# A change to a kernel

A Trainium2 kernel in raw Bass. Each change is traced through the code before it is run; then its result is given, and at the end why.

## The inputs

From the reference program:

~~~python
D_MODEL = 1024
BATCH = 1
SEQ = 256
DEPTH = 1
MIX_WIDTH = D_MODEL
RWKV_WIDTH = MIX_WIDTH // 2
POOL_WIDTH = MIX_WIDTH - RWKV_WIDTH
HEAD_SIZE = 64
N_HEADS = RWKV_WIDTH // HEAD_SIZE
D_DECAY_LORA = max(32, int(round(1.8 * RWKV_WIDTH ** 0.5 / 32)) * 32)
D_AAA_LORA = max(32, int(round(1.8 * RWKV_WIDTH ** 0.5 / 32)) * 32)
D_GATE_LORA = max(32, int(round(0.6 * RWKV_WIDTH ** 0.8 / 32)) * 32)
POOL_WINDOWS = (2, 4, 8, 16)
N_POOL_GROUPS = len(POOL_WINDOWS)
POOL_GROUP = POOL_WIDTH // N_POOL_GROUPS
D_FF = 256 * ((8 * D_MODEL // 3 + 255) // 256)
SPLIT_SIZES = (RWKV_WIDTH, RWKV_WIDTH, RWKV_WIDTH, D_DECAY_LORA, D_AAA_LORA, D_GATE_LORA, POOL_WIDTH)
RWKV_COLS = sum(SPLIT_SIZES[:6])
IN_COLS = sum(SPLIT_SIZES)
RMS_EPS = 1e-6
GN_EPS = 64e-5
L2_EPS = 1e-12
MIX_WIDTH_2 = D_MODEL
HEAD_DIM = 64
SWA_Q_HEADS = 8
SWA_KV_HEADS = 2
SWA_GROUP = SWA_Q_HEADS // SWA_KV_HEADS
WINDOW = 128
BLOCK = 128
DIFF_HEADS = 4
DIFF_VDIM = 2 * HEAD_DIM
Q_BLOCK = 128
def setup_inputs(seed=0):
    out = dict(first_inputs(seed))
    for name, value in second_inputs(seed + 1).items():
        if name != "x":
            out[name + "_2"] = value
    return out
def setup_inputs(seed=0):
    import zlib
    import numpy as np
    out = dict(_drawn_inputs(seed))
    spreads = {}
    factors = {'w_lora_up': 5.965,
     'a0': 3.165,
     'ln_b': 2.758,
     'g_mix_2': 3.094,
     'sinks_2': 8.0,
     'g_diff_2': 5.406,
     'g_cross_2': 8.0,
     'g_mem_2': 8.0,
     'g_mlp_2': 9.703,
     'g_final_2': 7.953}
    for name, (base, spread) in spreads.items():
        noise = np.random.default_rng([zlib.crc32(name.encode()), seed]).standard_normal(out[name].shape)
        drawn = base * np.exp(spread * noise) if base else spread * noise
        out[name] = __import__('jax').numpy.asarray(drawn.astype(out[name].dtype))
    for name, factor in factors.items():
        out[name] = (out[name] * factor).astype(out[name].dtype)
    return out
~~~

## The kernel

This version passes the check below. Parts that the changes do not touch are left out, as marked.

~~~python
import math
from contextlib import ExitStack
import numpy as np
import concourse.bass as bass
from concourse import mybir
F32 = mybir.dt.float32
F32R = mybir.dt.float32r
I32 = mybir.dt.int32
ALU = mybir.AluOpType
ACT = mybir.ActivationFunctionType
AX_X = mybir.AxisListType.X
P = 128
D = 1024
T = 256
# ... lines 15 to 17 left out
NF = RW // P
# ... lines 19 to 25 left out
PAD = max(WINDOWS)
# ... lines 27 to 57 left out
                  ("ln_w", 4), ("ln_b", 4), ("pool_scale", 4), ("mu_shift", 13), ("mu_tail", 1), ("g_diff_2", 1)):
    VEC_ROWS[_name] = _at
    _at += _n
N_VEC = _at
# ... lines 62 to 68 stand in the diff
    _at += _n
N_CONST = _at
N_FIRST = CONST_COLS["swap32"][0]
def constants():
    c = np.zeros((P, N_CONST), np.float32)
    def put(name, value):
        a, n = CONST_COLS[name]
        c[:, a:a + n] = value
    i, j = np.arange(P)[:, None], np.arange(P)[None, :]
    put("ident", i == j)
    put("swap32", j == (i ^ 32))
    put("swap64", j == (i ^ 64))
# ... lines 81 to 92 stand in the diff
    put("invc", np.concatenate([1.0 / np.minimum(t1, w) for w in WINDOWS])[None])
    put("freq", (np.float32(10000.0) ** (-(2 * (np.arange(P) % 32)).astype(np.float32) / np.float32(64)))[:, None])
    put("sign", np.where(np.arange(P) % 64 < 32, -1.0, 1.0)[:, None])
    q = np.arange(2 * NF)
    put("heads", np.concatenate([q[None] == 2 * f + i // 64 for f in range(NF)], 1))
    put("spread", np.concatenate([i == 2 * f + j // 64 for f in range(NF)], 1))
    put("eps", RMS_EPS)
    put("eps_group", GN_EPS)
    put("eps_block", NORM_EPS)
    return c
def build(nc, t, out):
    ctx = ExitStack()
    with ctx:
# ... lines 106 to 113 left out
        CON = sb("CON", [P, N_CONST])
# ... lines 115 to 120 left out
        arena = sb("arena", [P, AN])
        PS = [ctx.enter_context(nc.psum_tensor(f"ps{i}", [P, 512], F32)) for i in range(8)]
        def ar(off, *shape):
            n = int(np.prod(shape))
            assert off + n <= AN, (off, shape)
            v = arena[:, off:off + n]
            if len(shape) == 2:
                v = v.rearrange("p (a b) -> p a b", a=shape[0])
            return v
        def con(name, rows=P):
            a, n = CONST_COLS[name]
            return CON[0:rows, a:a + n]
# ... lines 133 to 135 left out
        ident = con("ident")
# ... lines 137 to 153 left out
        SQ = IP
        YO = PV
        GV = ar(1024 * 9, NF, P)
        MB = 12 * 1024
# ... lines 158 to 164 stand in the diff
            return YZ[f // 2][:, 4 * (f % 2) + m, :]
        MX = ar(MB + 512 * 6, NF, T)
        DP = ar(MB + 512 * 14, NF, T)
        EX = MB + 512 * 16
# ... lines 169 to 185 left out
        def heads(f):
            a = CONST_COLS["heads"][0] + 8 * f
            return CON[:, a:a + 8]
        def spread(f):
            a = CONST_COLS["spread"][0] + P * f
            return CON[0:8, a:a + P]
# ... lines 192 to 201 left out
        def each(cols):
            return cols.rearrange("p (a b) -> p a b", b=1).broadcast_to([P, cols.shape[-1], P])
        def window(g, first=0, last=PAD + T):
            return PB[g % 2][:, g - g % 2:g - g % 2 + 1, first:last]
# ... lines 206 to 237 left out
        def sems(names):
            return [ctx.enter_context(nc.semaphore(n)) for n in names.split()]
        unit_used, quarter_used, hi_ready, lo_ready = \
            sems("unit_used quarter_used hi_ready lo_ready")
        const_in, table_in, rows_zero, rows_in, first_in, warm_set, mem_in, small_in, gain_in, pos_in = \
            sems("const_in table_in rows_zero rows_in first_in warm_set mem_in small_in gain_in pos_in")
        out_done, = sems("out_done")
        vec_tp, vec_ready, ss, rms, xn, tp, xt_hi = \
            sems("vec_tp vec_ready ss rms xn tp xt_hi")
        xt_ready, x_upd, rrb_mm, rrb_ready, fac_ready = \
            sems("xt_ready x_upd rrb_mm rrb_ready fac_ready")
        g_low, g_raw, g_sum, silu, u_low, u_sum, h_val, h_hi, h_ready = \
            sems("g_low g_raw g_sum silu u_low u_sum h_val h_hi h_ready")
        r_low, r_sum, r_hi, r_ready = \
            sems("r_low r_sum r_hi r_ready")
        w_zero, w_low, w_sum, w_scaled, w_lerp, w_mix, lora_act, lora_mm, sw_done, sa_done = \
            sems("w_zero w_low w_sum w_scaled w_lerp w_mix lora_act lora_mm sw_done sa_done")
        sg_done, sq_ready, ssq_mm, ec_ready, dec_done, kk_ready, bp_ready = \
# ... lines 256 to 263 stand in the diff
            sems("mean_mm gd_ready var_mm gn_inv gn_mm gn_std bias_ready gain_ready y_val y_hi yt_ready")
        pooled, pool_mm, pool_hi = \
            sems("pooled pool_mm pool_hi")
        rope_arg, rope_tab, lam_arg, lam_exp, q_low, q_sum, rope_mm, rope_done = \
            sems("rope_arg rope_tab lam_arg lam_exp q_low q_sum rope_mm rope_done")
        vt_mm, vt_ev, sc_mm, sc_sum, sc_max, sc_exp, p_ready, pt_mm = \
            sems("vt_mm vt_ev sc_mm sc_sum sc_max sc_exp p_ready pt_mm")
        pt_ev, pv_mm, o_hi, rec_ready, cp_ready, od_ss, od_std, od_norm, odt_mm = \
            sems("pt_ev pv_mm o_hi rec_ready cp_ready od_ss od_std od_norm odt_mm")
        c_low, c_sum, ct_mm, ct_ev = \
            sems("c_low c_sum ct_mm ct_ev")
        own_dve, = sems("own_dve")
# ... lines 276 to 278 left out
        def bc(ap, n):
            return ap.rearrange("p (a b) -> p a b", a=1).broadcast_to([P, n, ap.shape[-1]])
# ... lines 281 to 296 left out
                 [[(j, m, kb) for m in range(2) for kb in range(2)] for j in (6, 8)] + \
                 [[(10, m, 0) for m in range(4)]]
        W_BANKS, Q_BANKS, C_BANKS = (4, 5, 2, 3), (4, 5, 0, 1), (4, 5, 6, 7)
        N_MIXED = NF + NT
# ... lines 301 to 306 stand in the diff
        @block.sync
        def _(sp):
            def load(n, dn, src):
                if n >= RAW:
# ... lines 311 to 315 left out
            def cols(name, lo=None):
                v = t[name][0].rearrange("(c p) n -> p c n", p=P)
                return v[:, :, lo:lo + P] if lo is not None else v
            def rows(name):
                return t[name][0].rearrange("(j p) n -> p j n", p=P)
            sp.dma_start(CON[:, 0:N_FIRST], t["consts"][:, 0:N_FIRST]).then_inc(const_in, 16)
# ... lines 322 to 326 left out
            def load_ffn(b, pre, first):
                g, u, d = pre + "_w_gate", pre + "_w_up", pre + "_w_down"
                for n, src in ((0, cols(g, 0)), (1, cols(u, 0)), (2, cols(g, P))):
                    if not first:
                        load(b + n, 0, src)
                with sp.Fori(0, 10) as i:
                    for k in range(2):
                        for m in range(3):
# ... lines 335 to 337 left out
                            elif m == 1:
                                src = rows(d)[:, bass.ds(i * 2 + k, 1), :]
# ... lines 340 to 343 left out
                load(b + 64, 0, rows(d)[:, 20:21, :])
                load(b + 65, 0, rows(d)[:, 21:22, :])
            load_ffn(B_FFN1, "ffn1", True)
            for i, c in enumerate(WIN_COLS):
                load(B_WIN + i, 0, cols("w_in", c))
            for i, c in enumerate((4, 5, 6, 7, 0, 1, 2, 3)):
                load(B_WOUT + i, 0, rows("w_out")[:, c:c + 1, :])
            load_ffn(B_FFN2, "ffn2", False)
            sp.wait_ge(x_upd, 4 * 2)
            sp.dma_start(GFIN, t["final_norm"].rearrange("(a n) -> a n", a=1).broadcast_to([P,
                D])).then_inc(gain_in, 16)
            sp.dma_start(MEMX, t["mem_2"][0].rearrange("(a p) n -> p a n", p=P)).then_inc(mem_in, 16)
            sp.dma_start(POSI.bitcast(I32), t["positions_2"].broadcast_to([P, T])).then_inc(pos_in, 16)
            for k, name in enumerate(("lambda_q1_2", "lambda_k1_2", "lambda_q2_2", "lambda_k2_2")):
                sp.dma_start(LAMV[:, k, :], t[name].broadcast_to([P, 64])).then_inc(pos_in, 16)
            sp.dma_start(SNK, t["sinks_2"].broadcast_to([P, 8])).then_inc(pos_in, 16)
# ... lines 360 to 363 left out
            for c in range(KC):
                load(B_WOUT2 + c, 0, rows("w_out_2")[:, c:c + 1, :])
            for i in range(KC):
                load(B_CQ + i, 0, cols("w_cq_2", i * P))
            for c in range(KC):
                load(B_CO + c, 0, rows("w_co_2")[:, c:c + 1, :])
            load(B_MLP, 0, cols("w_up_2", 0))
            up, down = cols("w_up_2"), rows("w_down_2")
# ... lines 372 to 379 left out
            sp.dma_start(GFIN, t["g_final_2"].rearrange("(a n) -> a n", a=1).broadcast_to([P,
# ... lines 381 to 386 left out
        def _(pe):
            def mm(o, st, mv, start=True, stop=True):
                return pe.matmul(o, st, mv, start=start, stop=stop, skip_group_check=True)
            def a_unit(n, dn, bank, after=None):
                pe.wait_ge(lo_ready, n + 1 + dn)
                s = n % RING
                for c in range(KC):
                    if after and c % 2 == 0:
                        pe.wait_ge(xt_ready, 4 * NTP[after] + c // 2 + 1)
                    cs = slice(c * P, (c + 1) * P)
# ... lines 397 to 451 left out
            def ffn(b, f):
# ... lines 453 to 470 left out
                if f == 0:
# ... lines 472 to 474 left out
                    pe.transpose(PS[7][:, KC:N_VEC], ROWS[0:N_VEC - KC, :],
                                 ident[0:N_VEC - KC, 0:N_VEC - KC]).then_inc(vec_tp, 1)
# ... lines 477 to 481 left out
            def mix():
                def lora(f):
                    fs = slice(f * P, (f + 1) * P)
# ... lines 485 to 494 left out
                for i in range(N_WIN):
# ... lines 496 to 510 left out
                    if i == 14:
# ... lines 512 to 516 left out
                        for k in range(2):
                            mm(PS[6 + k][:, :], con("blk"), DP[:, 2 * k:2 * k + 2, :]).then_inc(bp_mm, 1)
                def products(f, terms, done):
                    for k, (a, b) in enumerate(terms):
                        for c in range(NT):
                            cs, m = slice(c * P, (c + 1) * P), 2 * k + c
                            for hh, hp in enumerate((TOP, BOTTOM)):
# ... lines 524 to 527 left out
                for c in range(NT):
                    for f in range(NF):
                        last = pe.transpose(PS[2 + c][:, f * P:(f + 1) * P], PV[:, f, c * P:(c + 1) * P], ident)
# ... lines 531 to 533 left out
                products(0, lk, lk_mm)
                products(2, lk, lk_mm)
                pe.wait_ge(bon_done, 1)
                for k, src in enumerate((AA, K2)):
                    for f in range(NF):
                        last = pe.transpose(PS[6 + k][:, f * P:(f + 1) * P], src[:, f, 0:P], ident)
                    last.then_inc(tok_mm, 1)
                pe.wait_ge(tok_ev, 2)
                products(1, lk, lk_mm)
                pe.wait_ge(tok_ev, 4)
                products(3, lk, lk_mm)
                def first(n):
# ... lines 546 to 565 stand in the diff
                            pe.wait_ge(x1_ev, 2 * p + i + 1)
# ... lines 567 to 584 stand in the diff
                        first(2 * p + i)
                    for i in range(2):
                        outward(2 * p + i)
                    corrections(1, p)
                for k in range(1, 6):
                    if k > 1:
# ... lines 591 to 611 stand in the diff
                    for m in range(4):
                        ms = slice(64 * m, 64 * m + 64)
                        last = mm(PS[1 + 2 * (f // 2)][TOP, (f % 2) * T + 64 * m:(f % 2) * T + 64 * m + 64],
                                  TP[BOTTOM, f, ms], yf(f, m)[BOTTOM, BOTTOM])
# ... lines 616 to 628 left out
                def residual(c):
                    if c:
                        pe.wait_ge(s_s_ev, 1)
                    for f in range(NF):
                        if c:
                            mm(PS[4][:, f * P:(f + 1) * P], KK[:, f, P:2 * P], STB[:, f, :], stop=False)
                        for hh in range(2):
                            last = mm(PS[4][:, f * P + 64 * hh:f * P + 64 * hh + 64], ULK[:, f, hh, 2 + c, :],
                                      vt(c, f, hh), start=(c == 0))
                    last.then_inc(s_r_mm, 1)
# ... lines 639 to 645 stand in the diff
                            hs = slice(f * P + 64 * hh, f * P + 64 * hh + 64)
                            last = mm(PS[5][:, hs], yf(f, 2 * hh + c), RU[c][:, 0, hs])
                    last.then_inc(s_u_mm, 1)
                def states():
                    pe.wait_ge(s_u_ev, 1)
                    for f in range(NF):
                        fs = slice(f * P, (f + 1) * P)
# ... lines 653 to 655 left out
                def outputs(c):
                    pe.wait_ge(s_u_ev, c + 1)
                    if c == 0:
                        pe.wait_ge(mm_ready, 8)
                    else:
                        pe.wait_ge(s_y_ev, 1)
                    for f in range(NF):
                        fs = slice(f * P, (f + 1) * P)
                        if c:
                            mm(PS[7][:, fs], STB[:, f, :], PR[:, f, P:2 * P], stop=False)
                        for hh, hp in enumerate((TOP, BOTTOM)):
                            mm(PS[7][hp, fs], RU[c][:, 1, f * P + 64 * hh:f * P + 64 * hh + 64], MM[:, f, hh, c, :],
                               start=(c == 0), stop=False)
                        for hh, hp in enumerate((TOP, BOTTOM)):
                            last = mm(PS[7][hp, fs], vt(c, f, hh), MM[:, f, hh, 2 + c, :], start=False)
                    last.then_inc(s_y_mm, 1)
                def mean(c):
# ... lines 673 to 675 left out
                    mm(PS[6 - 2 * c][:, :], con("blk"), YO[:, :, c * P:(c + 1) * P]).then_inc(mean_mm, 1)
# ... lines 677 to 719 left out
            def attention():
                def turn_value(i):
# ... lines 722 to 725 left out
                    for tt in range(NT):
                        last = pe.transpose(PS[6 + i % 2][:, tt * P:(tt + 1) * P], CTM[:, i % 2, tt * P:(tt + 1) * P],
                                            ident)
# ... lines 729 to 748 left out
                for i in range(N_WIN2 + 1):
# ... lines 750 to 764 left out
                    else:
                        if n_rope >= 2:
                            pe.wait_ge(rope_done, n_rope - 1)
                        mm(PS[6 - 4 * (n_rope % 2)][:, 0:T], con("swap32"), QKV[:, k, :]).then_inc(rope_mm, 1)
                        n_rope += 1
                pe.wait_ge(rope_done, n_rope)
                mm(PS[6][:, 0:T], con("swap64"), QKV[:, 4, :]).then_inc(rope_mm, 1)
# ... lines 772 to 918 left out
            pe.transpose(PS[7][:, 0:KC], FIRST, ident[0:KC, 0:KC]).then_inc(vec_tp, 1)
# ... lines 920 to 935 left out
        def _(act):
            def split_hi(n, i=None):
                c = 16 * (n // RAW + 1)
                act.wait_ge(raw_full[n % RAW], c if i is None else i * (16 * RING // RAW) + c)
                if n >= RING:
                    act.wait_ge(unit_used, n - RING + 1 if i is None else i * RING + (n - RING + 1))
                act.activation(whi[:, n % RING, :], raw[:, n % RAW, :], ACT.Copy).then_inc(hi_ready, 1)
# ... lines 943 to 947 left out
            def norm_sums(q, src, upd, tiles=range(NT)):
                if q and 0 in tiles:
                    act.activation(SMALL[:, 346 + q:347 + q], con("eps"), ACT.Sqrt)
                for tt in tiles:
# ... lines 952 to 959 left out
                    act.activation(MS[:, tt:tt + 1], SS[:, tt:tt + 1], ACT.Sqrt, scale=1.0 / D,
                                   bias=con("eps" if q in RMS_NORMS else "eps_block")).then_inc(rms, 1)
            def row_scale(dst, bank, q):
                act.wait_ge(rrb_mm, q)
                act.activation(dst, bank[:, 0:T], ACT.Copy).then_inc(rrb_ready, 1)
# ... lines 965 to 973 left out
            def ffn(b, f):
                J = FC * f
                def chunk(j, i=None):
# ... lines 977 to 979 left out
                    def next_split(k):
                        n = b + 3 * j + 4 + k
                        if n < N_UNITS:
                            split_hi(n, i)
                            if i is None:
# ... lines 985 to 989 left out
                    act.activation(GL[:, q, :], PS[4 + q][:, T:2 * T], ACT.Copy).then_inc(g_low, 1)
# ... lines 991 to 994 left out
                    act.activation(UL[:, q, :], PS[6 + q][:, T:2 * T], ACT.Copy).then_inc(u_low, 1)
# ... lines 996 to 1002 left out
                    act.activation(H[:, q, 0:T], HS[:, q, :], ACT.Copy).then_inc(h_hi, 1)
# ... lines 1004 to 1018 left out
            def low(i, n, bank, dst, sem_low, sem_sum, base=0):
# ... lines 1020 to 1023 left out
                act.activation(dst[:, i % 2, :], bank[:, T:2 * T], ACT.Copy).then_inc(sem_low, 1)
            def mix():
                def lerp(k):
# ... lines 1027 to 1030 left out
                    act.activation(WDF[:, k % 2, :], WRAW[:, k % 2, 0:T], ACT.Copy, scale=mu).then_inc(w_lerp, 1)
                row_scale(RRB_MIX, PS[0], RRB_N["mix"])
                act.wait_ge(w_zero, 6)
                for i in range(N_WIN):
# ... lines 1035 to 1037 left out
                    if i == 2:
                        act.wait_ge(w_mix, 2)
                        act.activation(LW[0:32, :], LBUF[0:32, 0, :], ACT.Tanh).then_inc(lora_act, 1)
                        act.activation(LW[32:64, :], LBUF[32:64, 0, :], ACT.Copy).then_inc(lora_act, 1)
                        act.activation(LG[64:128, :], LBUF[64:128, 0, :], ACT.Sigmoid).then_inc(lora_act, 1)
                        act.activation(LG[0:32, :], LBUF[0:32, 1, :], ACT.Sigmoid).then_inc(lora_act, 1)
                    if 5 <= i < 5 + NF:
# ... lines 1045 to 1052 left out
                        act.activation(GG[:, f, :], gate[:, 0:T], ACT.Copy).then_inc(sg_done, 1)
                    if i == 10:
# ... lines 1055 to 1062 left out
                        for f in range(NF):
                            act.activation(KK[:, f, :], PK[:, f, :], ACT.Copy, scale=vec("k_k", f)).then_inc(ec_base, 1)
# ... lines 1065 to 1071 left out
                for b, dst in enumerate((VTOK[:, 0, :], VTOK[:, 1, :], BTOK, KTOK)):
                    act.wait_ge(tok_mm, b + 1)
                    act.activation(dst, PS[(2, 3, 6, 7)[b]][:, :], ACT.Copy).then_inc(tok_ev, 1)
                def four(cols):
                    return cols.rearrange("p (a b) -> p a b", a=4)
                for p in range(2):
                    for i in range(2):
# ... lines 1079 to 1085 stand in the diff
                        act.wait_ge(mm_mm, n + 1)
                        for hh in range(2):
                            act.activation(MM[:, f, hh, :, :], four(PS[2 * f + hh][:, :]), ACT.Copy).then_inc(mm_ev, 1)
                for k in range(1, 6):
                    for p in range(2):
# ... lines 1091 to 1101 stand in the diff
                        act.wait_ge(bias_ready, 1)
                        for f in range(NF):
                            ins = act.activation(GG[:, f, :], GG[:, f, :], ACT.Copy, scale=vec("ln_w", f))
                        ins.then_inc(gain_ready, 1)
                for g in range(2):
                    act.wait_ge(t6_mm, g + 1)
                    act.activation(TP[BOTTOM, 2 * g:2 * g + 2, :], PS[4 + 2 * g][BOTTOM, :].rearrange("p (a b) -> p a b",
                        a=2), ACT.Copy).then_inc(t6_ev, 1)
                for g in range(NF):
                    act.wait_ge(pool_mm, g // 2 + 1)
                    act.activation(XT[:, 4 + g, 0:T], PS[2 * (g // 2)][:, (g % 2) * T:(g % 2 + 1) * T], ACT.Copy,
                                   scale=vec("pool_scale", g)).then_inc(pool_hi, 1)
                for g in range(2):
                    act.wait_ge(y12_mm, g + 1)
                    act.activation(YZ[g][TOP, :, BOTTOM], PS[1 + 2 * g][TOP, :].rearrange("p (a b) -> p a b", a=8),
                                   ACT.Copy).then_inc(y12_ev, 1)
                def outward(c):
                    act.wait_ge(s_y_mm, c + 1)
                    act.activation(YO[:, :, c * P:(c + 1) * P], four(PS[7][:, :]), ACT.Copy).then_inc(s_y_ev, 1)
                def deviation(c):
                    act.wait_ge(var_mm, c + 1)
                    act.activation(GVR[0:8, c, :], PS[6 - 2 * c][0:8, 0:P], ACT.Sqrt, scale=1.0 / 64,
                                   bias=con("eps_group", 8)).then_inc(gn_std, 1)
                def upper(c):
                    act.wait_ge(y_val, c + 1)
                    act.activation(XT[:, 0:4, c * P:(c + 1) * P], YO[:, :, c * P:(c + 1) * P], ACT.Copy).then_inc(y_hi, 1)
                for c in range(NT):
                    act.wait_ge(s_r_mm, c + 1)
                    act.activation(RU[c][:, 0, :], PS[4][:, :], ACT.Copy).then_inc(s_r_ev, 1)
                    act.wait_ge(s_u_mm, c + 1)
                    act.activation(RU[c][:, 1, :], PS[5][:, :], ACT.Copy).then_inc(s_u_ev, 1)
# ... lines 1133 to 1142 left out
            def attention():
# ... lines 1144 to 1157 left out
                for i in range(N_WIN2 + 1):
# ... lines 1159 to 1167 left out
                    if k == 5 or k >= 14:
                        act.wait_ge(vt_mm, n_vt + 1)
                        for tt in range(NT):
                            ins = act.activation(VT2[:, tt, n_vt * P:(n_vt + 1) * P],
                                                 PS[7 - 4 * (n_vt % 2)][:, tt * P:(tt + 1) * P], ACT.Copy,
# ... lines 1173 to 1176 left out
                def exponents(k):
# ... lines 1178 to 1188 left out
                    if kind == "swa":
                        q = slice(4 * j, 4 * j + len(maps))
                        act.activation(ESK[:, q], ESK[:, q], ACT.Exp).then_inc(sc_exp, 1)
                def turned(k):
                    act.wait_ge(pt_mm, k + 1)
                    act.activation(PTS[:, GROUPS[k], :], PS[4 + k % 4][:, :], ACT.Copy).then_inc(pt_ev, 1)
# ... lines 1195 to 1212 left out
                act.activation(ODS, ODS, ACT.Sqrt, scale=1.0 / P, bias=con("eps_block")).then_inc(od_std, 1)
# ... lines 1214 to 1233 left out
            def cross():
# ... lines 1235 to 1249 left out
                for h in range(4):
                    act.wait_ge(pt_mm, 9 + h + 1)
                    act.activation(CPT[:, h, :], PS[4 + h][:, :], ACT.Copy).then_inc(pt_ev, 1)
# ... lines 1253 to 1260 left out
            def mlp():
                def chunk(j, i=None):
# ... lines 1263 to 1272 left out
                    act.activation(UL[:, q, :], PS[4 + q][:, T:2 * T], ACT.Copy).then_inc(r_low, 1)
# ... lines 1274 to 1276 left out
                    act.activation(H[:, q, 0:T], HS[:, q, :], ACT.Copy).then_inc(r_hi, 1)
# ... lines 1278 to 1312 left out
        def _(dve):
            own = Count()
            add, sub, mul, mx, mn = ALU.add, ALU.subtract, ALU.mult, ALU.max, ALU.min
            def split_lo(n, i=None):
                dve.wait_ge(hi_ready, n + 1 if i is None else i * RING + (n + 1))
                if n >= RING:
                    dve.wait_ge(unit_used, n - RING + 1 if i is None else i * RING + (n - RING + 1))
# ... lines 1320 to 1423 left out
            def mix():
# ... lines 1425 to 1434 left out
                for i in range(N_WIN):
# ... lines 1436 to 1448 left out
                    if i == 9:
                        dve.wait_ge(sw_done, NF)
                        for f in range(NF):
                            for c in range(NT):
                                cs = slice(c * P, (c + 1) * P)
# ... lines 1454 to 1504 left out
                def four(cols):
                    return cols.rearrange("p (a b) -> p a b", a=4)
                def window_sum(k):
                    n, first = 1 << k, k - k % 2
                    dst = PB[k % 2][:, first:, 2 * n - 1:]
# ... lines 1510 to 1516 left out
                def window_mean(g):
                    win = WINDOWS[g]
                    s, first = window(g, PAD), window(g, PAD, PAD + win)
# ... lines 1520 to 1525 left out
                    dve.tensor_tensor(tm, first, CON[:, a:a + win].rearrange("p (a b) -> p a b", a=1),
# ... lines 1527 to 1530 left out
                    dve.tensor_tensor(first, tm, pp[:, :, 0:win], sub).then_inc(pooled, 1)
                def strict(n):
                    f = F_ORDER[n]
                    dve.wait_ge(lk_mm, n + 1)
                    for hh in range(2):
                        dve.tensor_tensor(ULK[:, f, hh, :, :], four(PS[2 * f + hh][:, :]), bc(con("lt"), 4),
                                          mul).then_inc(own_dve, own.next())
                    dve.wait_ge(own_dve, own.n)
                    one = ident.rearrange("p (a b c) -> p a b c", a=1, b=1).broadcast_to([P, 2, 2, P])
# ... lines 1540 to 1558 stand in the diff
                        dve.wait_ge(mm_ev, 2 * n + hh + 1)
                        dve.tensor_tensor(MM[:, f, hh, :, :], MM[:, f, hh, :, :], bc(con("le"), 4),
                                          mul).then_inc(mm_ready, 1)
                strict(0)
# ... lines 1563 to 1581 left out
                        dve.wait_ge(sg_done, NF)
                        for f in range(NF):
                            ins = dve.scalar_tensor_tensor(BON[:, f, :], BON[:, f, :], vec("ln_b", f), GG[:, f, :], add, mul)
                        ins.then_inc(bias_ready, 1)
# ... lines 1586 to 1593 stand in the diff
                def centre(c):
                    yo = YO[:, :, c * P:(c + 1) * P]
                    dve.wait_ge(mean_mm, c + 1)
                    dve.scalar_tensor_tensor(yo, four(PS[6 - 2 * c][:, :]), -1.0 / 64, yo, mul, add).then_inc(own_dve, own.next())
# ... lines 1598 to 1607 left out
                def finish(c):
# ... lines 1609 to 1611 left out
                    dve.tensor_tensor(yo, four(PS[6 - 2 * c][:, :]), yo, mul).then_inc(own_dve, own.next())
                    dve.wait_ge(own_dve, own.n)
                    dve.tensor_tensor(yo, yo, BON[:, :, c * P:(c + 1) * P], add).then_inc(y_val, 1)
                def lower(c):
                    cs = slice(c * P, (c + 1) * P)
# ... lines 1617 to 1622 left out
                for f in range(NF):
                    ins = dve.scalar_tensor_tensor(STB[:, f, :], PS[6][:, f * P:(f + 1) * P], FAC[:, f:f + 1], con("blk"),
# ... lines 1625 to 1631 left out
                lower(0)
# ... lines 1633 to 1635 left out
                lower(1)
# ... lines 1637 to 1639 left out
            def rope_args():
                C1, big = 6.28125, 12582912.0
                C2 = float(np.float32(2 * math.pi - C1))
# ... lines 1643 to 1645 left out
                dve.tensor_scalar(ANG, POSF, con("freq"), None, mul).then_inc(own_dve, own.next())
# ... lines 1647 to 1663 left out
                dve.tensor_scalar(RA[1], RA[1], con("sign"), None, mul).then_inc(rope_arg, 1)
# ... lines 1665 to 1675 left out
            def attention():
# ... lines 1677 to 1730 left out
                def maxima(k):
# ... lines 1732 to 1747 left out
                    else:
                        dve.scalar_tensor_tensor(s, ps, 0.125, bc(con("diag"), m), mul, add).then_inc(sc_sum, 1)
# ... lines 1750 to 1796 left out
            def cross():
# ... lines 1798 to 1816 left out
                def normalise(j):
# ... lines 1818 to 1821 left out
                    dve.tensor_tensor(turner(6 + j, 0, 2).rearrange("p (a b) -> p a b", a=2), bc(ident, 2),
# ... lines 1823 to 1835 left out
            def mlp():
                def chunk(j, i=None):
                    dj = 0 if i is None else i * 3
# ... lines 1839 to 1886 left out
        def _(pool):
# ... lines 1888 to 1904 left out
            for k in range(4):
                step = -(-(N_CONST - N_FIRST) // 4)
                a, e = N_FIRST + k * step, min(N_CONST, N_FIRST + (k + 1) * step)
                pool.wait_ge(unit_used, 8 + 6 * k)
                pool.dma_start(CON[:, a:e], t["consts"][:, a:e]).then_inc(table_in, 16)
            pool.dma_start(LWA[0:32, 0, :], t["w_lora_up"][0]).then_inc(small_in, 16)
            pool.dma_start(LWA[32:64, 1, :], t["a_lora_up"][0]).then_inc(small_in, 16)
            pool.dma_start(LWG[64:128, :], t["g_lora_up"][0, 0:64, :]).then_inc(small_in, 16)
            pool.dma_start(LWG[0:32, :], t["g_lora_up"][0, 64:96, :]).then_inc(small_in, 16)
            pool.dma_start(WPL[:, :, :], t["w_pool"][0].rearrange("g c d -> c g d")).then_inc(small_in, 16)
            for n, a in enumerate((LWA[32:64, 0, :], LWA[0:32, 1, :], LWG[32:64, :], LG[32:64, :], WRAW[:, :, 0:1], PP[:, :, 0:PAD])):
# ... lines 1916 to 1923 stand in the diff
                pool.tensor_tensor(turner(j, 0, m).rearrange("p (a b) -> p a b", a=m), bc(ident, m),
                                   each(REC[:, 4 * j:4 * j + m]), ALU.mult).then_inc(p_ready, 1)
                pool.wait_ge(p_ready, k + 1)
NAMES_IN = ("x ffn1_norm ffn1_w_gate ffn1_w_up ffn1_w_down mix_norm w_in mu_shift w0 w_lora_up a0 a_lora_up "
# ... lines 1928 to 1948 left out
~~~

## The check

Each version is built for the chip and then run in the instruction-level simulator with its race detector on. The run must end, and the outputs must be finite and agree with the reference within bounds. A version can fail by a data race, a semaphore race, a deadlock, NaN or inf, wrong values, a read of memory that it has not written, or a refusal by the build. The simulator fills memory that was never written with NaN and refuses most reads of bytes that still belong to an earlier tile.

## Change 1, to the kernel above

~~~diff
--- before.py
+++ after.py
@@ -62,7 +62,7 @@
 CONST_COLS = {}
 _at = 0
 for _name, _n in [("ident", P), ("eps", 1), ("eps_block", 1), ("eps_group", 1), ("swap32", P), ("swap64", P), ("blk", P), ("lt", P), ("le", P),
-                  ("first", P // 2)] + [(f"step{k}", P // 2) for k in range(1, 6)] + \
+                  ("first", P // 4)] + [(f"step{k}", P // 4) for k in range(1, 5)] + \
                  [("prev", P), ("diag", P), ("invc", 4 * PAD), ("freq", 1), ("sign", 1),
                      ("heads", NF * 8), ("spread", NF * P)]:
     CONST_COLS[_name] = (_at, _n)
@@ -81,12 +81,12 @@
     put("blk", (i // 64) == (j // 64))
     put("lt", i < j)
     put("le", i <= j)
-    half = np.arange(P // 2)
-    for k in range(6):
-        pair = (half[:, None] >> (k + 1)) == (half[None] >> (k + 1))
-        lower = pair & (((half[:, None] >> k) & 1) == 1) & (((half[None] >> k) & 1) == 0)
-        unit = half[:, None] == half[None]
-        put(f"step{k}" if k else "first", np.tile(unit | (lower if k else lower.T), (2, 1)))
+    at = np.arange(P // 4)
+    for k in range(5):
+        pair = (at[:, None] >> (k + 1)) == (at[None] >> (k + 1))
+        lower = pair & (((at[:, None] >> k) & 1) == 1) & (((at[None] >> k) & 1) == 0)
+        unit = at[:, None] == at[None]
+        put(f"step{k}" if k else "first", np.tile(unit | (lower if k else lower.T), (4, 1)))
     put("prev", np.where(j > i, 0.0, NEG))
     put("diag", np.where(j <= i, 0.0, NEG))
     t1 = np.arange(1, PAD + 1)
@@ -158,7 +158,8 @@
         ULK = ar(MB, 32 * P).rearrange("p (f h m s) -> p f h m s", f=NF, h=2, m=4)
         MM = ar(MB + 4096, 32 * P).rearrange("p (f h m s) -> p f h m s", f=NF, h=2, m=4)
         TP = ar(1024 * 2, NF, T)
-        XY = ar(1024 * 8, NF, 2 * T)
+        XY = ar(1024 * 8, NF, T)
+        X64 = ar(1024 * 9, NF, T)
         YZ = [ar(1024 * (4 + 3 * g), 8, P) for g in range(2)]
         RU = [ar(1024 * (8 + 2 * c), 2, 4 * P) for c in range(NT)]
         def yf(f, m):
@@ -256,8 +257,8 @@
             sems("sg_done sq_ready ssq_mm ec_ready dec_done kk_ready bp_ready")
         bp_mm, bon_done, tok_mm, tok_ev, nrm_inv, nrm_mm, omk_ready, ec_base = \
             sems("bp_mm bon_done tok_mm tok_ev nrm_inv nrm_mm omk_ready ec_base")
-        lk_mm, y_first, x1_mm, x1_ev, mm_mm, mm_ev, mm_ready, t_mm, t_ev, xy_mm, xy_ev, yf_ev, yf_zero = \
-            sems("lk_mm y_first x1_mm x1_ev mm_mm mm_ev mm_ready t_mm t_ev xy_mm xy_ev yf_ev yf_zero")
+        lk_mm, y_first, x1_mm, x1_ev, mm_mm, mm_ev, mm_ready, t_mm, t_ev, xy_mm, xy_ev, yf_ev, yf_zero, x_diag, y_diag = \
+            sems("lk_mm y_first x1_mm x1_ev mm_mm mm_ev mm_ready t_mm t_ev xy_mm xy_ev yf_ev yf_zero x_diag y_diag")
         t6_mm, t6_ev, y12_mm, y12_ev, s_r_mm, s_r_ev, s_u_mm, s_u_ev, s_y_mm, s_y_ev, s_s_mm, s_s_ev = \
             sems("t6_mm t6_ev y12_mm y12_ev s_r_mm s_r_ev s_u_mm s_u_ev s_y_mm s_y_ev s_s_mm s_s_ev")
         mean_mm, gd_ready, var_mm, gn_inv, gn_mm, gn_std, bias_ready, gain_ready, y_val, y_hi, yt_ready = \
@@ -301,6 +302,7 @@
         PAIRS = ((0, 2), (1, 3))
         F_ORDER = (0, 2, 1, 3)
         TOP, BOTTOM = slice(0, 64), slice(64, 128)
+        QUARTERS = [slice(32 * q, 32 * q + 32) for q in range(4)]
         ORDER = list(range(6, 12)) + list(range(6))
         GROUPS = [6, 7, 8, 0, 1, 2, 3, 4, 5]
         BLOCK_AT = {b: (g, i) for g, bs in enumerate(BLOCKS) for i, b in enumerate(bs)}
@@ -546,20 +548,24 @@
                     f = F_ORDER[n]
                     pe.wait_ge(y_first, n + 1)
                     for m in range(4):
-                        ms = slice(64 * m, 64 * m + 64)
-                        for rows in (TOP, BOTTOM):
-                            last = mm(PS[2 * f][rows, ms], XY[rows, f, T + 64 * m:T + 64 * m + 64], ident[rows, rows])
+                        ms, ys = slice(32 * m, 32 * m + 32), slice(P + 32 * m, P + 32 * m + 32)
+                        for rows in QUARTERS:
+                            last = mm(PS[2 * f][rows, ms], XY[rows, f, ys], ident[rows, rows])
                     last.then_inc(x1_mm, 1)
                 def outward(n):
                     f = F_ORDER[n]
                     pe.wait_ge(x1_ev, n + 1)
                     products(f, ((AA, PR), (K2, PR)), mm_mm)
                 def tiles(p):
-                    one, two = PAIRS[p]
-                    for first_rows, second_rows in ((TOP, BOTTOM), (BOTTOM, TOP)):
-                        for m in range(4):
-                            yield one, m, first_rows
-                            yield two, m, second_rows
+                    for m in range(4):
+                        for f in PAIRS[p]:
+                            for rows in QUARTERS:
+                                yield f, m, rows
+                def joints(p):
+                    for m in range(4):
+                        for f in PAIRS[p]:
+                            for h in range(2):
+                                yield f, m, QUARTERS[2 * h], QUARTERS[2 * h + 1]
                 def corrections(k, p):
                     for i, f in enumerate(PAIRS[p]):
                         if k == 1:
@@ -567,18 +573,33 @@
                             pe.wait_ge(mm_ev, 4 * p + 2 * i + 2)
                         else:
                             pe.wait_ge(xy_ev, 4 * (k - 2) + 2 * p + i + 1)
-                    for f, m, rows in tiles(p):
-                        ms = slice(64 * m, 64 * m + 64)
-                        last = mm(PS[2 * f][rows, ms], ULK[rows, f, m // 2, m % 2, rows], XY[rows, f, ms])
+                    if k < 5:
+                        for f, m, rows in tiles(p):
+                            ms = slice(32 * m, 32 * m + 32)
+                            last = mm(PS[2 * f][rows, ms], ULK[rows, f, m // 2, m % 2, rows], XY[rows, f, ms])
+                    else:
+                        for f, m, early, late in joints(p):
+                            ms = slice(32 * m, 32 * m + 32)
+                            last = mm(PS[2 * f][late, ms], ULK[early, f, m // 2, m % 2, late], XY[early, f, ms])
                     last.then_inc(t_mm, 1)
                 def merged(k, p):
                     pe.wait_ge(t_ev, 4 * (k - 1) + 2 * p + 2)
                     for f, m, rows in tiles(p):
-                        ms, ys = slice(64 * m, 64 * m + 64), slice(T + 64 * m, T + 64 * m + 64)
+                        ms, ys = slice(32 * m, 32 * m + 32), slice(P + 32 * m, P + 32 * m + 32)
                         mm(PS[2 * f + 1][rows, ms], XY[rows, f, ys], TP[rows, f, ms])
                     for f, m, rows in tiles(p):
-                        ms, ys = slice(64 * m, 64 * m + 64), slice(T + 64 * m, T + 64 * m + 64)
+                        ms, ys = slice(32 * m, 32 * m + 32), slice(P + 32 * m, P + 32 * m + 32)
                         last = mm(PS[2 * f + 1][rows, ys], TP[rows, f, ms], XY[rows, f, ys])
+                    last.then_inc(xy_mm, 1)
+                def joined(p):
+                    pe.wait_ge(t_ev, 4 * 4 + 2 * p + 2)
+                    for f, m, early, late in joints(p):
+                        ms, ys = slice(32 * m, 32 * m + 32), slice(P + 32 * m, P + 32 * m + 32)
+                        if late == QUARTERS[1]:
+                            mm(PS[2 * f + 1][late, ms], XY[late, f, ys], TP[late, f, ms])
+                    for f, m, early, late in joints(p):
+                        ms, ys = slice(32 * m, 32 * m + 32), slice(P + 32 * m, P + 32 * m + 32)
+                        last = mm(PS[2 * f + 1][early, ys], TP[late, f, ms], XY[late, f, ys])
                     last.then_inc(xy_mm, 1)
                 for p in range(2):
                     for i in range(2):
@@ -591,21 +612,26 @@
                         for p in range(2):
                             corrections(k, p)
                     for p in range(2):
-                        merged(k, p)
+                        if k < 5:
+                            merged(k, p)
+                        else:
+                            joined(p)
                 for g in range(NF):
                     pe.wait_ge(pooled, g + 1)
                     last = mm(PS[2 * (g // 2)][:, (g % 2) * T:(g % 2 + 1) * T], WPL[:, g, :], window(g, PAD))
                     if g % 2:
                         last.then_inc(pool_mm, 1)
                 pe.wait_ge(xy_ev, 20)
+                pe.wait_ge(x_diag, 2)
                 for f in range(NF):
                     for m in range(4):
                         ms = slice(64 * m, 64 * m + 64)
                         last = mm(PS[4 + 2 * (f // 2)][BOTTOM, (f % 2) * T + 64 * m:(f % 2) * T + 64 * m + 64],
-                                  ULK[TOP, f, m // 2, m % 2, BOTTOM], XY[TOP, f, ms])
+                                  ULK[TOP, f, m // 2, m % 2, BOTTOM], X64[TOP, f, ms])
                     if f % 2:
                         last.then_inc(t6_mm, 1)
                 pe.wait_ge(yf_ev, 4)
+                pe.wait_ge(y_diag, 8)
                 for f in range(NF):
                     if f % 2 == 0:
                         pe.wait_ge(t6_ev, f // 2 + 1)
@@ -639,7 +665,6 @@
                 def solved(c):
                     if c == 0:
                         pe.wait_ge(y12_ev, 2)
-                        pe.wait_ge(yf_zero, 2)
                     pe.wait_ge(s_r_ev, c + 1)
                     for f in range(NF):
                         for hh in range(2):
@@ -1079,7 +1104,7 @@
                         n = 2 * p + i
                         f = F_ORDER[n]
                         act.wait_ge(x1_mm, n + 1)
-                        act.activation(XY[:, f, 0:T], PS[2 * f][:, 0:T], ACT.Copy).then_inc(x1_ev, 1)
+                        act.activation(XY[:, f, 0:P], PS[2 * f][:, 0:P], ACT.Copy).then_inc(x1_ev, 1)
                     for i in range(2):
                         n = 2 * p + i
                         f = F_ORDER[n]
@@ -1091,11 +1116,24 @@
                         for i, f in enumerate(PAIRS[p]):
                             act.wait_ge(xy_mm, 2 * (k - 1) + p + 1)
                             if k < 5:
-                                act.activation(XY[:, f, :], PS[2 * f + 1][:, :], ACT.Copy).then_inc(xy_ev, 1)
+                                act.activation(XY[:, f, :], PS[2 * f + 1][:, 0:T], ACT.Copy).then_inc(xy_ev, 1)
                             else:
-                                act.activation(YZ[f // 2][TOP, 4 * (f % 2):4 * (f % 2) + 4, TOP],
-                                               four(PS[2 * f + 1][TOP, T:2 * T]), ACT.Copy)
-                                act.activation(XY[TOP, f, 0:T], PS[2 * f + 1][TOP, 0:T], ACT.Copy).then_inc(xy_ev, 1)
+                                late = QUARTERS[1]
+                                act.activation(four(X64[late, f, :])[:, :, 0:32], four(PS[2 * f + 1][late, 0:P]),
+                                               ACT.Copy).then_inc(xy_ev, 1)
+                    if k == 4:
+                        act.wait_ge(xy_ev, 16)
+                        act.wait_ge(yf_zero, 7)
+                        for q in range(2):
+                            rows = QUARTERS[q]
+                            act.activation(X64[rows, :, :].rearrange("p f (m s) -> p f m s", m=4)[:, :, :, 32 * q:32 * q + 32],
+                                           XY[rows, :, 0:P].rearrange("p f (m s) -> p f m s", m=4), ACT.Copy).then_inc(x_diag, 1)
+                    if k == 5:
+                        for g in range(2):
+                            for rows in QUARTERS:
+                                act.activation(YZ[g][rows, :, rows].rearrange("p (f m) s -> p f m s", f=2),
+                                               XY[rows, 2 * g:2 * g + 2, P:T].rearrange("p f (m s) -> p f m s", m=4),
+                                               ACT.Copy).then_inc(y_diag, 1)
                     if k == 1:
                         split_to(B_WOUT + RING)
                     if k == 3:
@@ -1540,19 +1578,22 @@
                     dve.tensor_tensor(ULK[:, f, :, 0:2, :], ULK[:, f, :, 0:2, :], one, add).then_inc(own_dve, own.next())
                     dve.wait_ge(own_dve, own.n)
                     a = CONST_COLS["first"][0]
-                    for rows in (TOP, BOTTOM):
-                        y = XY[rows, f, T:2 * T].rearrange("p (h c s) -> p h c s", h=2, c=2)
-                        mask = CON[rows, a:a + 64].rearrange("p (a b c) -> p a b c", a=1, b=1).broadcast_to([64, 2, 2, 64])
+                    for rows in QUARTERS:
+                        y = XY[rows, f, P:T].rearrange("p (h c s) -> p h c s", h=2, c=2)
+                        mask = CON[rows, a:a + 32].rearrange("p (a b c) -> p a b c", a=1, b=1).broadcast_to([32, 2, 2, 32])
                         ins = dve.tensor_tensor(y, ULK[rows, f, :, 0:2, rows], mask, mul)
-                        if rows is TOP:
+                        if rows is QUARTERS[3]:
+                            ins.then_inc(y_first, 1)
+                        else:
                             ins.then_inc(own_dve, own.next())
-                        else:
-                            ins.then_inc(y_first, 1)
                 def corrected(k, p):
                     for f in PAIRS[p]:
                         dve.wait_ge(t_mm, 2 * (k - 1) + p + 1)
-                        dve.tensor_tensor(four(TP[:, f, :]), four(PS[2 * f][:, 0:T]), bc(con(f"step{k}"), 4),
-                                          mul).then_inc(t_ev, 1)
+                        if k < 5:
+                            dve.tensor_tensor(four(TP[:, f, 0:P]), four(PS[2 * f][:, 0:P]), bc(con(f"step{k}"), 4),
+                                              mul).then_inc(t_ev, 1)
+                        else:
+                            dve.tensor_copy(TP[:, f, 0:P], PS[2 * f][:, 0:P]).then_inc(t_ev, 1)
                 def causal(n):
                     f = F_ORDER[n]
                     for hh in range(2):
@@ -1586,8 +1627,10 @@
                 for p in range(2):
                     for f in PAIRS[p]:
                         dve.wait_ge(xy_mm, 8 + p + 1)
-                        dve.tensor_copy(YZ[f // 2][BOTTOM, 4 * (f % 2):4 * (f % 2) + 4, BOTTOM],
-                                        four(PS[2 * f + 1][BOTTOM, T:2 * T])).then_inc(yf_ev, 1)
+                        for early, late in ((QUARTERS[0], QUARTERS[1]), (QUARTERS[2], QUARTERS[3])):
+                            ins = dve.tensor_copy(YZ[f // 2][early, 4 * (f % 2):4 * (f % 2) + 4, late],
+                                                  four(PS[2 * f + 1][early, P:T]))
+                        ins.then_inc(yf_ev, 1)
                 for g in range(NF):
                     dve.wait_ge(pool_hi, 2 * (g // 2) + 2)
                     rest(4 + g, PS[2 * (g // 2)][:, (g % 2) * T:(g % 2 + 1) * T], vec("pool_scale", g)).then_inc(yt_ready, 1)
@@ -1916,8 +1959,11 @@
                 pool.memset(a, 0.0).then_inc(w_zero, 1)
                 pool.wait_ge(w_zero, n + 1)
             pool.wait_ge(mm_mm, 4)
-            for g in range(2):
-                pool.memset(YZ[g][BOTTOM, :, TOP], 0.0).then_inc(yf_zero, 1)
+            zeroed = [X64[QUARTERS[0], :, :]] + [YZ[g][r, :, c] for g in range(2) for r, c in
+                      ((BOTTOM, TOP), (QUARTERS[1], QUARTERS[0]), (QUARTERS[3], QUARTERS[2]))]
+            for n, part in enumerate(zeroed):
+                pool.memset(part, 0.0).then_inc(yf_zero, 1)
+                pool.wait_ge(yf_zero, n + 1)
             for k, j in enumerate(ORDER):
                 m = len(JOBS[j][2])
                 pool.wait_ge(rec_ready, k + 1)
~~~

### Trace

1. Hunks in order.
- Constants: `first` and `step1..4` become 32 wide, `step5` goes, and masks are tiled 4 times.
- Arena: `XY` shrinks to [4,256] at 8192..9216. `X64` is new at 9216..10240.
- Semaphores `x_diag` and `y_diag`; list `QUARTERS`.
- PE: `first`, `tiles`, `joints`, `corrections`, `merged`, `joined` work in 32x32 blocks on PS[2f] and PS[2f+1].
- PE: two waits added near t6 and y12. The t6 moving operand becomes `X64`. `wait_ge(yf_zero, 2)` leaves `solved`.
- ACT: `x1_ev` copies 128 columns, and new copies fill `X64` and the `YZ` diagonals.
- DVE: four-quarter `strict`, `corrected` with a plain copy at k=5, two copies per `yf_ev`.
- Pool: seven memsets instead of two.

2. Masks. `at` has 32 entries, so each tiled mask is [128,32], matching n=32. Level k joins blocks of 2^k, so k=0 (`first`) through k=4 finish 32x32 inverses. `con(f"step{k}")` is evaluated only under `k < 5`; no printed line names `step5`.

3. `strict`: `y = XY[rows, f, P:T]` splits into h=2, c=2, s=32. `ULK[rows, f, :, 0:2, rows]` and the mask are [32,2,2,32]. Both SBUF inputs start in the same quadrant. The three early quarters increment `own_dve` and the fourth increments `y_first`. Does `y_first` cover the first three? The Trainium skill's TensorE page describes the VectorE queue as strict FIFO, so the last op follows the others. `rows is QUARTERS[3]` is a true identity, since the loop iterates that list.

4. Write timing in the arena. The n=1 trip has f=2 and now writes 8832..8960 in `XY`; formerly 8704..9216 was first written for f=1 at n=2. Could a reader of the old tenant still be live? The old n=0 write already took 8192..8704 of the same 1024-column slot, but the names in that slot are in lines left out. The printed operands AA, K2 and PR do not show their offsets, so this remains a small unknown.

5. PE `first`: out[rows, 32m..] = Y^T times `ident[rows, rows]`, with K=32 and M=32. Starts 0/32/64/96 are legal tile positions. ACT copies 128 columns to X, and `outward` waits on `x1_ev`. Each quarter uses row tile q and column tile q, so no bank x quadrant receives two row tiles at once.

6. `merged`, k=1: PE waits t_ev 2 for p=0. X goes to PS[2f+1] columns 0:128 and Y to 128:256. Every matmul has start=True and stands alone, so cleared bits cost nothing. ACT copies columns 0:T to `XY[:, f, :]`. At k=3, p=1 the wait is 4*2+2+2=12, after three rounds of four; it fits. At k=4 the total reaches xy_ev 16 and t_ev 16.

7. k=5 corrections: out[late] = ULK[early, late]^T X[early] = L21 X11. No identity lies in that off-diagonal block, so dropping the mask is right. Quadrant Q1 of PS[2f] was last written from row tile 1 and now from row tile 0. Can they overlap? PE waits xy_ev 4*3+2p+i+1, which follows t_ev and the k=4 merge, so they cannot. `tensor_copy(TP[:, f, 0:P], ...)` also reads Q0 and Q2, which hold finite k=4 data written by TensorE. `joined` reads only `TP[late]`.

8. `joined`: t_ev wait 18 then 20, matching DVE's 16+4. X21 = (Y22)^T T21 = X22 L21 X11 lands in PS[2f+1][Q1]. Y12 = T21^T Y22 lands in [early, ys]. `late == QUARTERS[1]` compares slices by value. Bottom X is skipped; t6 needs only TOP X. xy_mm reaches 9 and 10, which ACT and DVE await.

9. Concurrent readers of PS[2f+1]: ACT reads Q1 columns 0:128; DVE reads Q0 and Q2 columns 128:256. The PSUM page places collisions per bank x quadrant; these quadrants differ. `y12` later writes TOP of PS[1] and PS[3] after `xy_ev` 20 and `yf_ev` 4, covering both readers.

10. Is `X64[TOP]` wholly written before t6? Q0 is memset over all columns, then its 0:32 blocks are copied by the q=0 trip. Q1 columns 32:64 come from q=1 and columns 0:32 from the k=5 copy (xy_ev 17..20). ACT waits `yf_zero` 7 before overwriting Q0, and `xy_ev` 16 before reading its own XY. PE waits xy_ev 20 and x_diag 2. Patterns are [32,4,4,32] on both sides, within four dimensions.

11. `YZ` coverage. Diagonal quarters: y_diag, 2*4=8. Q0xQ1 and Q2xQ3: DVE, one `yf_ev` per f, total 4. Q1xQ0, Q3xQ2 and BOTTOMxTOP: memset. TOPxBOTTOM: `y12_ev`. Index 4*(f%2)+m agrees with "(f m)". Y in XY columns 128:256 is final for 32x32 blocks after k=4, and k=5 leaves XY alone.

12. The removed `yf_zero` wait: who orders the memsets before PE reads `yf(f, m)`? Pool increments to 1+2*3=7, ACT waits 7 before `x_diag`, and PE waits `x_diag` 2 ahead of y12 and `solved`. That chain replaces it.

13. Deadlock question: ACT at k=4 needs pool, pool needs `mm_mm` 4, and PE gives that before its k loop. Pool's earlier waits in the lines shown concern units 8..26 and `w_zero`, which mix already needed. No cycle appears.

14. Reuse. RU[0] covers XY; ACT writes it after `s_r_mm`, later on PE than `joined` and than PE's wait for `y_diag` 8. GV covers part of `X64`; its exact writer is unprinted, but group norm follows `mean_mm`, after t6. ACT writes `TP[BOTTOM]` after `t6_mm`, past joined's TP reads. Pool's wider memsets follow mm_mm 4, after the product reads.

15. Weighing: no fault found. The riskiest new access is PE reading memset zeros in `YZ` without its own wait, closed by `act.wait_ge(yf_zero, 7)` with `pe.wait_ge(x_diag, 2)`. The hidden tenant of 8704..9216 is the residual risk. The version is expected to pass.

Verdict before the run: it passes the check (chance of passing: 87 in 100).

### Result

The version passed the check. It also gave the right result on a Trainium2 chip.

## Why change 1 passed

A near version failed with a data race:

~~~text
RaceCondition: Single-core race (core 0)
WRITE(arena) without proper synchronization with prior op WRITE(arena) which is Pool instruction #40, but this WRITE is only synchronized with Pool instructions through #39.
Prior Instruction I-7640 :  PL Memset wait:S[mm_mm]>=4 out=[dt.float32@arena_set+9216:[[24576, 32], [1, 1024]]] mode=Const constant=0  update:S[yf_zero]++1
Current Instruction I-4866 : ACT Activation wait:S[xy_ev]>=16 out=[dt.float32@arena_set+9216:[[24576, 32], [64, 16], [1, 32]]] in=[dt.float32@arena_set+8192:[[24576, 32], [256, 4], [1, 128]], 0, 1, 0] func=ActivationFunctionType.Copy  update:S[x_diag]++1
~~~

From that version to this one:

~~~diff
--- before.py
+++ after.py
@@ -624,5 +624,4 @@
                 pe.wait_ge(xy_ev, 20)
                 pe.wait_ge(x_diag, 2)
-                pe.wait_ge(yf_zero, 1)
                 for f in range(NF):
                     for m in range(4):
@@ -634,5 +633,4 @@
                 pe.wait_ge(yf_ev, 4)
                 pe.wait_ge(y_diag, 8)
-                pe.wait_ge(yf_zero, 7)
                 for f in range(NF):
                     if f % 2 == 0:
@@ -1126,4 +1124,5 @@
                     if k == 4:
                         act.wait_ge(xy_ev, 16)
+                        act.wait_ge(yf_zero, 7)
                         for q in range(2):
                             rows = QUARTERS[q]
~~~

The new X64 zeroing is where the near version broke. Pool clears the whole of `X64[QUARTERS[0], :, :]`, and ACT then writes the q=0 diagonal blocks of those same rows. The only link is `act.wait_ge(yf_zero, 7)` under `if k == 4:`.

The near version lacked that line. Its ACT copy waited only for `xy_ev` 16, which stands for PE, DVE and ACT work but not for this memset. The message names the pair: Pool memset I-7640 on `arena_set+9216`, 32 partitions by 1024 columns, and ACT I-4866 writing 16 blocks of 32 columns there. ACT was ordered with Pool only through #39, and the memset is #40. A late memset would erase the copied diagonal.

The near version's PE waits, `pe.wait_ge(yf_zero, 1)` and `pe.wait_ge(yf_zero, 7)`, ordered PE's reads but not this pair of writes. For that pair, 1 would be enough, since `zeroed` begins with X64. The value 7 (1 + 2*3) also covers the six YZ memsets. PE then gets them through `pe.wait_ge(x_diag, 2)`, so both PE waits can go.

The rule comes from the message: two writes to the same bytes by different engines need a semaphore path, even when every reader waits for both.

The trace in hindsight. The forecast was right. Step 10 decided it: "ACT waits `yf_zero` 7 before overwriting Q0" is the order that the near version lacked. Step 12 correctly followed 7 through `x_diag` 2 to PE.

No step that the verdict needs is false. Step 4 misstates one range: the old n=0 write in `strict` took `XY[rows, f, T:2 * T]`, which is 8448..8704, and 8192..8448 was filled only by ACT's later `x1_ev` copy. Recounted: t_ev 18 and 20, xy_mm 9 and 10, xy_ev 20, y_diag 8, yf_zero 7.

Step 15 ranked PE's reads of the YZ zeros as riskiest, while the near run broke at the write pair in X64; the same line closes both.

Steps 4 and 14 rested on left-out lines, about the earlier tenant of 8704..9216 and the writer of GV. The passing run settles both for the simulator. The chip run shows a right result, not an order for every timing.

To carry over. When a wide memset on one engine is followed by another engine's copy into part of it, check that the writing engine itself waits for the memset, directly or through a chain of other engines' waits; a reader that waits for both does not order the two writes. When a reader's wait is dropped, check that the semaphore it still waits on is raised only after a wait for every memset it needs.
